# A change to a kernel

A Trainium2 kernel in raw Bass for eight cores. Each change is traced through the code before it is run; then its result is given, and at the end why.

## The inputs

From the reference program:

~~~python
D_MODEL = 1024
BATCH = 1
SEQ = 256
DEPTH = 1
PLE_DIM = 256
MOBA_HEADS = 8
MOBA_HEAD_DIM = 64
MOBA_BLOCK = 256
MOBA_TOPK = 3
MOBA_Q_CHUNK = 32
ROPE_THETA = 500000.0
PARTIAL_ROT = MOBA_HEAD_DIM // 4
MOBA_W = MOBA_HEADS * MOBA_HEAD_DIM
MLA_HEADS = 8
MLA_Q_LORA = 512
MLA_KV_LORA = 256
MLA_NOPE = 64
MLA_ROPE = 32
MLA_V = 64
MLA_QK = MLA_NOPE + MLA_ROPE
MLA_ROPE_THETA = 10000.0
ATTN_Q_BLOCK = 128
PEER_HEADS = 8
PEER_N_KEYS = 128
PEER_N_EXPERTS = PEER_N_KEYS * PEER_N_KEYS
PEER_KEY_DIM = 256
PEER_TOPK = 16
PEER_TOKEN_CHUNK = 128
N_BRANCH = 2
IN_SPLITS = [MOBA_W, 2 * MOBA_W, 3 * MOBA_W, 3 * MOBA_W + MLA_Q_LORA,
             3 * MOBA_W + MLA_Q_LORA + MLA_KV_LORA,
             3 * MOBA_W + MLA_Q_LORA + MLA_KV_LORA + MLA_ROPE,
             3 * MOBA_W + MLA_Q_LORA + MLA_KV_LORA + MLA_ROPE + D_MODEL]
IN_COLS = 3 * MOBA_W + MLA_Q_LORA + MLA_KV_LORA + MLA_ROPE + N_BRANCH * D_MODEL
DEEPNORM_ALPHA = (2.0 * DEPTH) ** 0.25
NEG_INF = -1e30
def setup_inputs(seed: int = 0) -> dict:
    key = jax.random.key(seed)
    ks = jax.random.split(key, 24)
    f32 = jnp.float32
    L, D = DEPTH, D_MODEL
    def nrm(k, shape, scale):
        return jax.random.normal(k, shape, f32) * scale
    return {
        "x": nrm(ks[0], (BATCH, SEQ, D), 1.0),
        "p": nrm(ks[1], (DEPTH, BATCH, SEQ, PLE_DIM), 1.0),
        "w_in": nrm(ks[2], (L, D, IN_COLS), D ** -0.5),
        "b_gates": nrm(ks[3], (L, N_BRANCH, D), 0.02),
        "mla_q_norm": 1.0 + nrm(ks[4], (L, MLA_Q_LORA), 0.02),
        "w_q_up": nrm(ks[5], (L, MLA_Q_LORA, MLA_HEADS * MLA_QK), MLA_Q_LORA ** -0.5),
        "mla_kv_norm": 1.0 + nrm(ks[6], (L, MLA_KV_LORA), 0.02),
        "w_kv_up": nrm(ks[7], (L, MLA_KV_LORA, MLA_HEADS * (MLA_NOPE + MLA_V)), MLA_KV_LORA ** -0.5),
        "w_branch_moba": nrm(ks[8], (L, MOBA_W, D), MOBA_W ** -0.5),
        "w_branch_mla": nrm(ks[9], (L, MLA_HEADS * MLA_V, D), (MLA_HEADS * MLA_V) ** -0.5),
        "w_out": nrm(ks[10], (L, D, D), D ** -0.5 * DEEPNORM_BETA),
        "ln1_g": 1.0 + nrm(ks[11], (L, D), 0.02),
        "ln1_b": nrm(ks[12], (L, D), 0.02),
        "peer_w_q": nrm(ks[13], (L, D, PEER_HEADS * PEER_KEY_DIM), D ** -0.5),
        "peer_sub_keys": nrm(ks[14], (L, PEER_HEADS, 2, PEER_N_KEYS, PEER_KEY_DIM // 2), (PEER_KEY_DIM // 2) ** -0.5),
        "peer_u": nrm(ks[15], (L, PEER_N_EXPERTS, D), D ** -0.5),
        "peer_v": nrm(ks[16], (L, PEER_N_EXPERTS, D), DEEPNORM_BETA),
        "w_ple_proj": nrm(ks[17], (L, PLE_DIM, D), PLE_DIM ** -0.5 * DEEPNORM_BETA),
        "w_ple_gate": nrm(ks[18], (L, D, D), D ** -0.5),
        "b_ple_gate": nrm(ks[19], (L, D), 0.02),
        "ln2_g": 1.0 + nrm(ks[20], (L, D), 0.02),
        "ln2_b": nrm(ks[21], (L, D), 0.02),
    }
def setup_inputs(seed=0):
    import zlib
    import numpy as np
    out = dict(_drawn_inputs(seed))
    spreads = {}
    factors = {'b_gates': 8.0,
     'mla_q_norm': 7.383,
     'mla_kv_norm': 5.68,
     'b_ple_gate': 30.446,
     'ln2_g': 8.792,
     'ln2_b': 8.126}
    for name, (base, spread) in spreads.items():
        noise = np.random.default_rng([zlib.crc32(name.encode()), seed]).standard_normal(out[name].shape)
        drawn = base * np.exp(spread * noise) if base else spread * noise
        out[name] = __import__('jax').numpy.asarray(drawn.astype(out[name].dtype))
    for name, factor in factors.items():
        out[name] = (out[name] * factor).astype(out[name].dtype)
    return out
~~~

## The kernel

This version passes the check below. Parts that the changes do not touch are left out, as marked.

~~~python
from contextlib import ExitStack
import numpy as np
import concourse.bass as bass
from concourse import mybir
CORES = 8
P = 128
D = 1024
T = 256
NT = T // P
KD = D // P
TC = T // CORES
Q = P // TC
DQ = D // Q
KQ = DQ // P
H = 8
DH = 64
ROT = DH // 4
QLORA, KVLORA, ROPE = 512, 256, 32
DQK = DH + ROPE
W = H * DH
Q0, K0, V0, CQ0, CKV0 = 0, W, 2 * W, 3 * W, 3 * W + QLORA
GATE0 = CKV0 + KVLORA + ROPE
CKR = KVLORA + ROPE
KL, KK, KW = QLORA // P, KVLORA // P, W // P
PH, NK, DKH, TK = 8, 128, 128, 16
HP = 2 * PH
HQ = HP // Q
PLE = 256
KP = PLE // P
EXPERTS = NK * NK
GATHERS = PH * TK // Q
SLOTS = 8
LATE = 2
EXPERTS_FROM = (0, TK // 2, TK)
PLE_EARLY = 3
WE = 4
HALVES = 2
HC = DQ // HALVES
PROJ_BANKS = (2, 6)
ROUTE_BANKS = ((4, 5, 6), (0, 1, 3))
ALPHA = 2.0 ** 0.25
LN_EPS, RMS_EPS = 1e-5, 1e-6
NEG = -1e30
LOWEST = -3.0e38
# ... lines 45 to 47 left out
ALU = mybir.AluOpType
ACT = mybir.ActivationFunctionType
AX_X = mybir.AxisListType.X
M_ID, M_TOK, M_IOTA, M_COLS = 0, P, P + TC, P + TC + TK
HEAD = KD * (T + CKR)
C_POS, C_ROPE = 0, 1
ROPE_W = ROT + ROPE
OWN = NT
C_QN = C_ROPE + (NT + 1) * ROPE_W
C_KVN = C_QN + KL
C_P = C_KVN + KK
C_COLS = C_P + KP * TC
R_GATE, R_LN1, R_PLE, R_LN2 = 0, 2, 4, 5
ROWS = 7
R_POS, R_SEL = ROWS * DQ, ROWS * DQ + T
ROW_CHUNKS = R_SEL // 512
KB = 1024
class Steps:
    def __init__(self, sem):
        self.sem = sem
        self.n = 0
    def done(self, ins):
        ins.then_inc(self.sem, 1)
        self.n += 1
    def wait(self, eng):
        eng.wait_ge(self.sem, self.n)
def memory(nc):
    m = {}
    base = -(-nc.sbuf_base // 32) * 32
    def put(name, shape, off, dt=F32):
        m[name] = nc.alloc_sbuf_tensor_at(name, shape, dt, offset=base + off)
        return off + -(-int(np.prod(shape[1:])) * 4 // 32) * 32
    a, b, c, d = 0, 32 * KB, 64 * KB, 84 * KB
    o = put("w_k", [P, KD, W], a)
    o = put("w_v", [P, KD, W], o)
    assert o <= b
    put("w_br", [P, 2 * KW, D], a)
    put("pwq1", [P, KD, D], a)
    o = put("w_q", [P, KD, W], b)
    o = put("w_cq", [P, KD, QLORA], o)
    assert o <= c
    put("w_gate1", [P, KD, D], b)
    put("pwq0", [P, KD, D], b)
    o = put("w_q_up", [P, KL, H * DQK], c)
    o = put("w_kv_up", [P, KK, 2 * W], o)
    assert o <= d
    o = put("subk", [P, HP, NK], c)
    put("w_ple_proj", [P, HALVES * KP, Q * HC], o)
    put("w_gate0", [P, KD, D], d)
    put("w_out1", [P, KD // 2, D], d)
    put("w_ple_gate", [P, KD, D], d)
    for s in range(SLOTS):
        half = SLOTS // 2
        put(f"uv{s}", [P, 2 * D], (b if s < half else a) + s % half * 2 * D * 4)
    o = put("made", [P, M_COLS], d + 32 * KB)
    o = put("steps", [P, P], o, I32)
    o = put("turns", [P, TC], o, I32)
    o = put("count", [P, TK], o, I32)
    o = put("rows", [P, ROWS, DQ], o)
    o = put("mask", [P, T], o)
    o = put("x_own", [P, DQ], o)
# ... lines 109 to 121 left out
    t = put("yT", [P, 2, P], t)
    t = put("sig", [P, 2, DQ], t)
    assert t <= keys + NT * W * 4
    r = put("pq", [P, HQ, DKH], keys)
# ... lines 126 to 172 left out
    o = put("hT", [P, KQ, P], o)
    o = put("w_out0", [P, KD // 2, D], o)
    assert base + o <= nc.sbuf_usable_end, (base + o, nc.sbuf_usable_end)
    head = m["head"][:, 0:HEAD].rearrange("p (k d) -> p k d", k=KD)
    m["xT"], m["w_ckv"], m["consts"] = head[:, :, 0:T], head[:, :, T:T + CKR], m["head"][:, HEAD:HEAD + C_COLS]
    return m
WIDE = ("w_k", "w_q", "w_v", "w_cq", "w_gate0", "w_gate1", "w_br", "w_out", "pwq0", "pwq1")
BLOCKS = ("w_ple_gate", "w_ple_proj")
GAP = 1024
HEAD_PARTS = (0, HEAD // 2, HEAD + C_COLS)
PIECES = {"head": 2, "rows4": 1, "w_k": 2, "w_q": 1, "w_v": 2, "w_cq": 1, "w_kv_up": 1, "w_q_up": 1,
          "w_gate0": 1, "w_gate1": 1, "w_br": 2, "w_out0": 2, "w_out1": 2, "subk": 1, "pwq0": 4, "pwq1": 4, "w_ple_gate": KD,
          "w_ple_proj": HALVES * KP}
SIGNALS = (
    "rows_full rows_ready x_own_full x_own_ready ckv_full k_full q_full cq_full cq_mean_full v_full ckvT_full krT_full kT_full qT_full cqT_full qup_full knT_full "
    "vm_full gate_full qmT_full scores_full probsT_full y_full yT_full branch_full mergedT_full mix_full mean_full "
    "var_full hT_full hrep_full pq_full pqT_full sims_full proj_full rT_full logits_full mean2_full var2_full "
    "ckv_squared cq_squared k_copied q_copied cq_copied krT_ready kT_ready qz_ready v_ready knT_ready vm_ready "
    "qm_split sig_ready probs_ready probsT_ready yT_ready mergedT_ready hT_ready hrep_ready pq_ready pqT_ready "
    "ckv_root cq_root std_ready std2_ready centred bias2_ready gate_exp gelu_ready ple_sig rT_even rT_odd "
    "zeroed steps_made consts_made ckv_ready k_roped q_roped ckvT_ready cqT_ready qm_roped nmax_ready gate_biased y_ready merged_ready "
    "mean_part var_part h_ready experts_ready gate_in dot_ready diag_ready r_ready mean2_part var2_part out_ready "
    "late_experts_ready out_written values_done dve_step").split()
def rope(nc, dve, dv, src, dst, tmp, table, heads, rot, done):
    half = rot // 2
    cos = table[:, 0:half].unsqueeze(1).to_broadcast([P, heads, half])
    sin = table[:, half:rot].unsqueeze(1).to_broadcast([P, heads, half])
    a, b = (tmp[:, i, 0:heads * rot].rearrange("p (h d) -> p h d", d=rot) for i in range(2))
    for part in (slice(0, half), slice(half, rot)):
        dv.done(nc.vector.tensor_tensor(a[:, :, part], src[:, :, part], cos, ALU.mult))
    dv.done(nc.vector.scalar_tensor_tensor(out=b[:, :, 0:half], in0=src[:, :, half:rot], scalar=-1.0, in1=sin, op0=ALU.mult,
                                           op1=ALU.mult))
    dv.done(nc.vector.tensor_tensor(b[:, :, half:rot], src[:, :, 0:half], sin, ALU.mult))
    dv.wait(dve)
    done.done(nc.vector.tensor_tensor(dst, a, b, ALU.add))
    done.wait(dve)
def program(nc, io):
# ... lines 210 to 213 left out
    pT = m["consts"][:, C_P:C_P + KP * TC].rearrange("p (k t) -> p k t", k=KP)
    rows, small = m["rows"], m["small"]
    ss, rs = small[:, 0:NT], small[:, NT:2 * NT]
    cq_ss, cq_rs = small[:, 4:5], small[:, 5:6]
    mx, nmx, den, rden = (small[:, 8 + 4 * i:12 + 4 * i] for i in range(4))
    sums, squares, root = (small[:, 32 + 2 * i:34 + 2 * i] for i in range(3))
    sums2, squares2, mean_neg, var_bias = small[:, 74:76], small[:, 76:78], small[:, 78:79], small[:, 79:80]
    nbest, total, inverse = small[:, 64:66], small[:, 66:68], small[:, 68:70]
    warm, rms_eps, ln_eps = small[:, 70:72], small[:, 72:73], small[:, 73:74]
    with ExitStack() as ctx:
        ps = [ctx.enter_context(nc.psum_tensor(f"bank{b}", [P, 512], F32)) for b in range(8)]
        s = {n: ctx.enter_context(nc.semaphore(n)) for n in SIGNALS}
        loaded = {n: [ctx.enter_context(nc.semaphore(f"{n}_piece{i}_in")) for i in range(count)] for n, count in PIECES.items()}
        v_in = [ctx.enter_context(nc.semaphore(f"late_v{i}_in")) for i in range(LATE)]
        uv_in = [ctx.enter_context(nc.semaphore(f"uv_slot{i}_in")) for i in range(SLOTS)]
        block = ctx.enter_context(nc.Block())
        def tile(bank, c, a, b):
            return ps[bank][c * TC:(c + 1) * TC, a:b]
        def cut(x, c):
            return x[:, c * TC:(c + 1) * TC]
        def arrived(eng, name, k=0):
            steps = m[name].shape[1] // PIECES[name]
            if k % steps == 0:
                eng.wait_ge(loaded[name][k // steps], 16)
        @block.sync
        def _(sp):
            def load(name, pieces=None):
                steps = m[name].shape[1] // PIECES[name]
                for i in range(PIECES[name]) if pieces is None else pieces:
                    k = slice(i * steps, (i + 1) * steps)
                    sp.dma_start(m[name][:, k], io[name][:, k]).then_inc(loaded[name][i], 16)
            for i in range(PIECES["head"]):
                part = slice(HEAD_PARTS[i], HEAD_PARTS[i + 1])
                sp.dma_start(m["head"][:, part], io["head"][:, part]).then_inc(loaded["head"][i], 16)
            for name in ("rows4", "w_k", "w_q", "w_cq", "w_v", "w_kv_up", "w_q_up", "w_gate0"):
                load(name)
            sp.wait_ge(s["cq_full"], 1)
            load("w_gate1")
            sp.wait_ge(s["v_full"], 1)
            load("w_br")
            load("w_out0")
            sp.wait_ge(s["qup_full"], 1)
            sp.wait_ge(s["vm_full"], NT)
            load("subk")
            sp.wait_ge(s["gate_full"], 1)
            load("w_out1")
            sp.wait_ge(s["gate_full"], 2)
            load("pwq0")
            sp.wait_ge(s["branch_full"], 2)
            load("pwq1")
            sp.wait_ge(s["mix_full"], 1)
            load("w_ple_gate", range(PLE_EARLY))
            sp.wait_ge(s["out_ready"], 1)
            sp.dma_start(io["out"], m["y_out"][:]).then_inc(s["out_written"], 16)
            sp.wait_ge(s["out_written"], 16)
        @block.gpsimd
        def _(pool):
            def gather(dst, table, index, arrived):
                pool.indirect_dma_start(out=dst, out_offset=None, in_=table, in_offset=bass.IndirectOffsetOnAxis(ap=index, axis=0)
                                        ).then_inc(arrived, 16)
            nc.gpsimd.iota(m["steps"][:], pattern=[[-1, P]], base=0, channel_multiplier=1)
            nc.gpsimd.iota(m["count"][:], pattern=[[1, TK]], base=0, channel_multiplier=0).then_inc(s["steps_made"], 1)
            for g in range(GATHERS - LATE):
                if g in EXPERTS_FROM:
                    pool.wait_ge(s["experts_ready"], EXPERTS_FROM.index(g) + 1)
                if g >= SLOTS:
                    pool.wait_ge(s["values_done"], g - SLOTS + 1)
                else:
                    pool.wait_ge(s["pq_full"], g // (SLOTS // 2) + 1)
                gather(m[f"uv{g % SLOTS}"][:], io["uv"], m["expert"][:, g:g + 1], uv_in[g % SLOTS])
            halves = io["uv"].rearrange("e (w d) -> (e w) d", w=2)
            pool.wait_ge(s["late_experts_ready"], 1)
            for w in range(2):
                for i in range(LATE):
                    g = GATHERS - LATE + i
                    pool.wait_ge(s["values_done"], g - SLOTS + 1)
                    gather(m[f"uv{g % SLOTS}"][:, w * D:(w + 1) * D], halves, m["half_row"][:, w, i:i + 1],
                           (uv_in[g % SLOTS], v_in[i])[w])
            for k in range(PLE_EARLY, KD):
                pool.dma_start(m["w_ple_gate"][:, k], io["w_ple_gate"][:, k]).then_inc(loaded["w_ple_gate"][k], 16)
            for k in range(HALVES * KP):
                pool.dma_start(m["w_ple_proj"][:, k], io["w_ple_proj"][:, k]).then_inc(loaded["w_ple_proj"][k], 16)
        @block.tensor
        def _(pe):
            def all_tokens(name, bank, full):
                cols = m[name].shape[2]
                for k in range(KD):
                    arrived(pe, name, k)
                    for n in range(NT):
                        last = nc.tensor.matmul(ps[bank + n][:, 0:cols], m["xT"][:, k, n * P:(n + 1) * P],
                                                m[name][:, k, :], start=(k == 0), stop=(k == KD - 1))
                last.then_inc(full, 1)
            def quartered(bank, at, cols, stationary, name, first=True, begin=0, steps=None, final=True):
                steps = m[name].shape[1] if steps is None else steps
                for k in range(steps):
                    arrived(pe, name, begin + k)
                    for c in range(Q):
                        last = nc.tensor.matmul(tile(bank, c, at, at + cols), stationary(k),
                                                m[name][:, begin + k, c * cols:(c + 1) * cols],
                                                start=(first and k == 0), stop=(final and k == steps - 1))
                return last
            def turn(bank, at, x, width=P):
                return nc.tensor.transpose(ps[bank][0:width, at:at + P], x, ident)
            own = lambda k: m["xT"][:, k, 0:TC]
            of = lambda x: lambda k: cut(m[x][:, k % KQ, :], k // KQ)
            for k in range(KD):
                if k % (KD // PIECES["head"]) == 0:
                    pe.wait_ge(loaded["head"][k // (KD // PIECES["head"])], 16)
                for n in range(NT):
                    last = nc.tensor.matmul(ps[n][:, 0:CKR], m["xT"][:, k, n * P:(n + 1) * P], m["w_ckv"][:, k, :],
                                            start=(k == 0), stop=(k == KD - 1))
            last.then_inc(s["ckv_full"], 1)
            arrived(pe, "rows4")
            for i in range(ROW_CHUNKS):
                nc.tensor.matmul(ps[4 + i][:, :], m["rows4"][:, R_SEL:R_SEL + P], m["rows4"][:, i * 512:(i + 1) * 512],
                                 start=True, stop=True).then_inc(s["rows_full"], 1)
            all_tokens("w_k", 2, s["k_full"])
            pe.wait_ge(s["consts_made"], 1)
            for k in range(KD):
                c, i = divmod(k, KQ)
                last = nc.tensor.matmul(tile(7, c, i * P, (i + 1) * P), own(k), ident, start=True, stop=True)
            last.then_inc(s["x_own_full"], 1)
            pe.wait_ge(s["ckv_ready"], NT)
            for k in range(KK):
                for n in range(NT):
                    last = turn(0, (k * NT + n) * P, m["ckv"][:, n, k * P:(k + 1) * P])
            last.then_inc(s["ckvT_full"], 1)
            for n in range(NT):
                last = turn(1, n * P, m["ckv"][:, n, KVLORA:CKR], ROPE)
            last.then_inc(s["krT_full"], 1)
            quartered(6, 0, P, own, "w_q").then_inc(s["q_full"], 1)
            pe.wait_ge(s["x_own_ready"], 1)
            quartered(7, 0, P, own, "w_cq").then_inc(s["cq_full"], 1)
            for n in range(NT):
                pe.wait_ge(s["k_roped"], n + 1)
                for c in range(KW):
                    last = turn(2 + n, c * P, m["k"][:, n, c * P:(c + 1) * P])
                last.then_inc(s["kT_full"], 1)
            pe.wait_ge(s["cq_copied"], 1)
            turn(7, P, m["cq"][:]).then_inc(s["cqT_full"], 1)
            pe.wait_ge(s["q_roped"], 1)
            turn(6, P, m["q"][:]).then_inc(s["qT_full"], 1)
            all_tokens("w_v", 4, s["v_full"])
            pe.wait_ge(s["kT_ready"], NT)
            pe.wait_ge(s["cq_squared"], 1)
            nc.tensor.matmul(ps[3][:, 0:1], m["avg"][:], cq_ss, start=True, stop=True).then_inc(s["cq_mean_full"], 1)
            arrived(pe, "w_kv_up")
            pe.wait_ge(s["ckvT_ready"], 1)
            pe.wait_ge(s["krT_ready"], 1)
            for c in range(KW):
                for k in range(KK):
                    last = nc.tensor.matmul(ps[c // 2][:, c % 2 * T:(c % 2 + 1) * T],
                                            m["w_kv_up"][:, k, c * P:(c + 1) * P], m["ckvT"][:, k, :],
                                            start=(k == 0), stop=(k == KK - 1))
                if c % 2:
                    last.then_inc(s["knT_full"], 1)
            pe.wait_ge(s["cq_root"], 1)
            for n in range(NT):
                for k in range(KK):
                    last = nc.tensor.matmul(ps[2 + n][:, 0:W], m["ckvT"][:, k, n * P:(n + 1) * P],
                                            m["w_kv_up"][:, k, W:2 * W], start=(k == 0), stop=(k == KK - 1))
                last.then_inc(s["vm_full"], 1)
            pe.wait_ge(s["cqT_ready"], 1)
            quartered(7, 2 * P, 2 * DQK, lambda k: cut(m["cqT"], k), "w_q_up").then_inc(s["qup_full"], 1)
            pe.wait_ge(s["qz_ready"], 1)
            pe.wait_ge(s["v_ready"], NT)
            for e in range(2):
                for c in range(Q):
                    last = nc.tensor.matmul(tile(4, c, e * T, (e + 1) * T), cut(m["qz"][:, e, :], c), m["kT"][:, c, :],
                                            start=True, stop=True)
            last.then_inc(s["scores_full"], 1)
            pe.wait_ge(s["vm_ready"], NT)
            quartered(2, 0, DQ, own, "w_gate0").then_inc(s["gate_full"], 1)
            pe.wait_ge(s["qm_roped"], 2)
            turn(7, 0, m["qm"][:, 0:P])
            for e in range(2):
                last = turn(7, (1 + e) * P, m["qm"][:, P + e * ROPE:P + (e + 1) * ROPE], ROPE)
            last.then_inc(s["qmT_full"], 1)
            pe.wait_ge(s["qm_split"], 1)
            pe.wait_ge(s["knT_ready"], 2)
            for e in range(2):
                for c in range(Q):
                    nc.tensor.matmul(tile(5, c, e * T, (e + 1) * T), cut(m["qnz"][:, e, :], c), m["knT"][:, c, :],
                                     start=True, stop=False)
                    last = nc.tensor.matmul(tile(5, c, e * T, (e + 1) * T), cut(m["qrT"][:, e, :], c), m["krT"][:],
                                            start=False, stop=True)
            last.then_inc(s["scores_full"], 1)
            for b in range(2):
                pe.wait_ge(s["probs_ready"], 2 * b + 2)
                for e in range(2):
                    for n in range(NT):
                        last = turn(6 + b, (e * NT + n) * P, m["probs"][:, 2 * b + e, n * P:(n + 1) * P])
                last.then_inc(s["probsT_full"], 1)
            quartered(3, 0, DQ, own, "w_gate1").then_inc(s["gate_full"], 1)
            for b, values in enumerate(("v", "vm")):
                pe.wait_ge(s["probsT_ready"], b + 1)
                for e in range(2):
                    for n in range(NT):
                        for c in range(Q):
                            h = 2 * c + e
                            last = nc.tensor.matmul(tile(b, c, e * DH, (e + 1) * DH), cut(m["probsT"][:, 2 * b + e, n, :], c),
                                                    m[values][:, n, h * DH:(h + 1) * DH], start=(n == 0), stop=(n == NT - 1))
                last.then_inc(s["y_full"], 1)
            for b in range(2):
                pe.wait_ge(s["y_ready"], 2 * b + 2)
                turn(b, P, m["y"][:, b, :]).then_inc(s["yT_full"], 1)
            for b in range(2):
                pe.wait_ge(s["yT_ready"], b + 1)
                quartered(4 + b, 0, DQ, lambda k: cut(m["yT"][:, b, :], k), "w_br", begin=b * KW, steps=KW).then_inc(s["branch_full"], 1)
            pe.wait_ge(s["merged_ready"], 1)
            for i in range(KQ):
                last = turn(6, i * P, m["z"][:, i * P:(i + 1) * P])
            last.then_inc(s["mergedT_full"], 1)
            pe.wait_ge(s["mergedT_ready"], 1)
            quartered(7, 0, DQ, of("mergedT"), "w_out0", final=False)
            quartered(7, 0, DQ, lambda k: of("mergedT")(KD // 2 + k), "w_out1", first=False).then_inc(s["mix_full"], 1)
            pe.wait_ge(s["mean_part"], 1)
            nc.tensor.matmul(ps[0][:, 0:1], m["avg"][:], sums[:, 0:1], start=True, stop=True).then_inc(s["mean_full"], 1)
            pe.wait_ge(s["var_part"], 1)
            nc.tensor.matmul(ps[0][:, 2:3], m["avg"][:], squares[:, 0:1], start=True, stop=True).then_inc(s["var_full"], 1)
            pe.wait_ge(s["h_ready"], 1)
            for i in range(KQ):
                last = turn(1, i * P, m["h"][:, i * P:(i + 1) * P])
            last.then_inc(s["hT_full"], 1)
            def repeat(c):
                nc.tensor.matmul(ps[(2, 7)[c // 2]][:, c % 2 * DQ:(c % 2 + 1) * DQ], m["select"][:, c].rearrange("p j t -> p (j t)"),
                                 m["h"][:], start=True, stop=True).then_inc(s["hrep_full"], 1)
            repeat(0)
            pe.wait_ge(s["hT_ready"], 1)
            for e, (pq, turned, sims) in enumerate(ROUTE_BANKS):
                quartered(pq, 0, 2 * DKH, of("hT"), f"pwq{e}").then_inc(s["pq_full"], 1)
                pe.wait_ge(s["pq_ready"], e + 1)
                for i in range(2):
# ... lines 447 to 460 left out
            for c in range(Q):
                nc.tensor.matmul(tile(4, c, 0, DQ), cut(ident, c), rows[:, R_PLE, :], start=True, stop=False)
            for g in range(GATHERS):
                pe.wait_ge(s["diag_ready"], g + 1)
# ... lines 465 to 475 left out
            pe.wait_ge(s["rT_odd"], 1)
            quartered(4, 0, DQ, of("rT"), "w_ple_gate", first=False).then_inc(s["logits_full"], 1)
            for i in range(HALVES):
                for k in range(KP):
# ... lines 480 to 485 left out
            for i in range(HALVES):
                first, final = i == 0, i == HALVES - 1
                pe.wait_ge(s["mean2_part"], i + 1)
                mean = nc.tensor.matmul(ps[0][:, 0:1], m["avg"][:], sums2[:, i:i + 1], start=first, stop=final)
                if final:
                    mean.then_inc(s["mean2_full"], 1)
                pe.wait_ge(s["var2_part"], i + 1)
                square = nc.tensor.matmul(ps[3][:, 0:1], m["avg"][:], squares2[:, i:i + 1], start=first, stop=final)
            square.then_inc(s["var2_full"], 1)
        @block.scalar
        def _(act):
            def copy(dst, src):
                return nc.scalar.activation(dst, src, ACT.Copy)
            def spread(i, z, centred, var_part, var_full, std_ready):
                nc.scalar.activation(warm[:, 0:1], ident[:, 0:1], ACT.Sqrt)
                act.wait_ge(centred, 1)
                nc.scalar.activation(m["squared"][:], z, ACT.Square, accum_out=squares[:, i:i + 1]).then_inc(var_part, 1)
                act.wait_ge(var_full, 1)
                nc.scalar.activation(root[:, i:i + 1], ps[0][:, 2:3], ACT.Sqrt, bias=ln_eps).then_inc(std_ready, 1)
            act.wait_ge(s["ckv_full"], 1)
            for n in range(NT):
                nc.scalar.activation(m["sig"][:, n, :], ps[n][:, 0:KVLORA], ACT.Square,
                                     accum_out=ss[:, n:n + 1]).then_inc(s["ckv_squared"], 1)
            act.wait_ge(s["zeroed"], 1)
            act.wait_ge(s["ckv_squared"], NT)
            nc.scalar.activation(rs, ss, ACT.Sqrt, bias=rms_eps, scale=1.0 / KVLORA).then_inc(s["ckv_root"], 1)
            for i in range(ROW_CHUNKS):
                act.wait_ge(s["rows_full"], i + 1)
                chunk = rows[:].rearrange("p r d -> p (r d)")[:, i * 512:min((i + 1) * 512, ROWS * DQ)]
                copy(chunk, ps[4 + i][:, 0:chunk.shape[1]]).then_inc(s["rows_ready"], 1)
            act.wait_ge(s["k_full"], 1)
# ... lines 517 to 532 left out
            for e in range(2):
                r = slice(e * DH, (e + 1) * DH)
                last = copy(m["qz"][r, e, :], ps[6][r, P:2 * P])
            last.then_inc(s["qz_ready"], 1)
            act.wait_ge(s["v_full"], 1)
            for n in range(NT):
# ... lines 539 to 544 left out
            for n in range(NT):
                act.wait_ge(s["vm_full"], n + 1)
                copy(m["vm"][:, n, :], ps[2 + n][:, 0:W]).then_inc(s["vm_ready"], 1)
            act.wait_ge(s["qmT_full"], 1)
            for e in range(2):
# ... lines 550 to 562 left out
            for b in range(2):
                act.wait_ge(s["gate_biased"], b + 1)
                nc.scalar.activation(m["sig"][:, b, :], m["sig"][:, b, :], ACT.Sigmoid).then_inc(s["sig_ready"], 1)
            act.wait_ge(s["mergedT_full"], 1)
            copy(m["mergedT"][:].rearrange("p i t -> p (i t)"), ps[6][:, 0:DQ]).then_inc(s["mergedT_ready"], 1)
# ... lines 568 to 601 left out
        def _(dve):
            dv = Steps(s["dve_step"])
            ckv_ready, k_roped, q_roped, qm_roped = (Steps(x) for x in (s["ckv_ready"], s["k_roped"], s["q_roped"], s["qm_roped"]))
            def table(which, rot):
                o = C_ROPE + which * ROPE_W + (0 if rot == ROT else ROT)
                return m["consts"][:, o:o + rot]
            def scale_and_shift(i, z, gain, std_ready, out, done):
                dv.done(nc.vector.tensor_tensor(out, z, rows[:, gain, :], ALU.mult))
                dve.wait_ge(std_ready, 1)
                dv.done(nc.vector.reciprocal(root[:, i:i + 1], root[:, i:i + 1]))
                dv.wait(dve)
                nc.vector.scalar_tensor_tensor(out=out, in0=out, scalar=root[:, i:i + 1], in1=rows[:, gain + 1, :],
                                               op0=ALU.mult, op1=ALU.add).then_inc(done, 1)
            nc.vector.memset(rms_eps, RMS_EPS)
            nc.vector.memset(ln_eps, LN_EPS)
# ... lines 617 to 619 left out
            dve.wait_ge(s["steps_made"], 1)
            dv.done(nc.vector.tensor_scalar(ident, m["steps"][:], 0, None, ALU.is_equal))
            dv.done(nc.vector.tensor_copy(iota16, m["count"][:]))
            dv.done(nc.vector.tensor_scalar(m["turns"][:], m["steps"][:, 0:TC], TC - 1, None, ALU.bitwise_and))
            dv.wait(dve)
            dv.done(nc.vector.tensor_scalar(tok, m["turns"][:], 0, None, ALU.is_equal))
            dv.wait(dve)
            nc.vector.tensor_copy(m["select"][:], ident.rearrange("p (c t) -> p c t", c=Q).unsqueeze(2).to_broadcast([P, Q, Q, TC]))
            nc.vector.tensor_scalar(m["avg"][:].rearrange("p (j t) -> p j t", j=Q), tok.unsqueeze(1).to_broadcast([P, Q, TC]),
                                    1.0 / D, None, ALU.mult)
            dve.wait_ge(loaded["head"][1], 16)
            dve.wait_ge(s["rows_ready"], ROW_CHUNKS)
            nc.vector.tensor_scalar(m["mask"][:], ps[3 + ROW_CHUNKS][:, R_POS % 512:R_POS % 512 + T],
                                    m["consts"][:, C_POS:C_POS + 1], NEG, ALU.is_gt, ALU.mult).then_inc(s["consts_made"], 1)
            dve.wait_ge(s["ckv_root"], 1)
            dv.done(nc.vector.reciprocal(rs, rs))
            dv.wait(dve)
            for n in range(NT):
                dv.done(nc.vector.tensor_scalar(m["ckv"][:, n, 0:KVLORA], ps[n][:, 0:KVLORA], rs[:, n:n + 1], None, ALU.mult))
                rope(nc, dve, dv, ps[n][:, KVLORA:CKR].unsqueeze(1), m["ckv"][:, n, KVLORA:CKR].unsqueeze(1), m["rope_tmp"],
                     table(n, ROPE), 1, ROPE, ckv_ready)
            for n in range(NT):
                dve.wait_ge(s["k_copied"], n + 1)
                x = m["k"][:, n, :].rearrange("p (h d) -> p h d", d=DH)[:, :, 0:ROT]
                rope(nc, dve, dv, x, x, m["rope_tmp"], table(n, ROT), H, ROT, k_roped)
            dve.wait_ge(s["ckvT_full"], 1)
            nc.vector.tensor_tensor(m["ckvT"][:], ps[0][:, :].rearrange("p (k t) -> p k t", t=T),
                                    m["consts"][:, C_KVN:C_KVN + KK].unsqueeze(2).to_broadcast([P, KK, T]),
                                    ALU.mult).then_inc(s["ckvT_ready"], 1)
            dve.wait_ge(s["q_copied"], 1)
            x = m["q"][:].rearrange("p (h d) -> p h d", d=DH)[:, :, 0:ROT]
            rope(nc, dve, dv, x, x, m["rope_tmp"], table(OWN, ROT), 2, ROT, q_roped)
            dve.wait_ge(s["cq_root"], 1)
            dv.done(nc.vector.reciprocal(cq_rs, cq_rs))
            dve.wait_ge(s["cqT_full"], 1)
            nc.vector.tensor_tensor(m["cqT"][:].rearrange("p (c t) -> p c t", c=Q),
                                    ps[7][:, P:2 * P].rearrange("p (c t) -> p c t", c=Q),
                                    m["consts"][:, C_QN:C_QN + KL].unsqueeze(2).to_broadcast([P, KL, TC]),
                                    ALU.mult).then_inc(s["cqT_ready"], 1)
            dv.wait(dve)
            dve.wait_ge(s["qup_full"], 1)
            qm_roped.done(nc.vector.tensor_scalar(m["qm"][:], ps[7][:, 2 * P:2 * P + 2 * DQK], cq_rs, None, ALU.mult))
            qm_roped.wait(dve)
            x = m["qm"][:, P:2 * DQK].rearrange("p (e d) -> p e d", e=2)
            rope(nc, dve, dv, x, x, m["rope_tmp"], table(OWN, ROPE), 2, ROPE, qm_roped)
            for i in range(4):
                b, e = divmod(i, 2)
                dve.wait_ge(s["scores_full"], b + 1)
                dv.done(nc.vector.tensor_tensor_reduce(
                    out=m["probs"][:, i, :], in0=ps[4 + b][:, e * T:(e + 1) * T], in1=m["mask"][:],
                    scale=(DH ** -0.5, DQK ** -0.5)[b], scalar=LOWEST, op0=ALU.add, op1=ALU.max, accum_out=mx[:, i:i + 1]))
                dv.wait(dve)
                nc.vector.tensor_scalar(nmx[:, i:i + 1], mx[:, i:i + 1], -1.0, None, ALU.mult).then_inc(s["nmax_ready"], 1)
            dve.wait_ge(s["gate_full"], 1)
            nc.vector.tensor_tensor(m["sig"][:, 0, :], ps[2][:, 0:DQ], rows[:, R_GATE, :], ALU.add).then_inc(s["gate_biased"], 1)
            dve.wait_ge(s["probs_ready"], 4)
            dv.done(nc.vector.reciprocal(rden, den))
            dv.wait(dve)
            for b in range(2):
                dve.wait_ge(s["y_full"], b + 1)
                for e in range(2):
                    i = 2 * b + e
                    nc.vector.tensor_scalar(m["y"][:, b, e * DH:(e + 1) * DH], ps[b][:, e * DH:(e + 1) * DH],
                                            rden[:, i:i + 1], None, ALU.mult).then_inc(s["y_ready"], 1)
            dve.wait_ge(s["gate_full"], 2)
            nc.vector.tensor_tensor(m["sig"][:, 1, :], ps[3][:, 0:DQ], rows[:, R_GATE + 1, :], ALU.add).then_inc(s["gate_biased"], 1)
            for b in range(2):
                dve.wait_ge(s["sig_ready"], b + 1)
                dve.wait_ge(s["branch_full"], b + 1)
                dv.done(nc.vector.tensor_tensor(m["sig"][:, b, :], ps[4 + b][:, 0:DQ], m["sig"][:, b, :], ALU.mult))
            dv.wait(dve)
            nc.vector.tensor_tensor(m["z"][:], m["sig"][:, 0, :], m["sig"][:, 1, :], ALU.add).then_inc(s["merged_ready"], 1)
            dve.wait_ge(s["mix_full"], 1)
            nc.vector.scalar_tensor_tensor(out=m["z"][:], in0=m["x_own"][:], scalar=ALPHA, in1=ps[7][:, 0:DQ], op0=ALU.mult,
                                           op1=ALU.add, accum_out=sums[:, 0:1]).then_inc(s["mean_part"], 1)
            dve.wait_ge(s["mean_full"], 1)
            nc.vector.tensor_scalar(m["z"][:], m["z"][:], ps[0][:, 0:1], None, ALU.subtract).then_inc(s["centred"], 1)
            dve.wait_ge(s["centred"], 1)
            scale_and_shift(0, m["z"][:], R_LN1, s["std_ready"], m["h"][:], s["h_ready"])
            def top16(pairs):
                for src, _, vals, _ in pairs:
                    dv.done(nc.vector.max(vals[:, 0:8], src))
                dv.wait(dve)
                for src, rest, vals, idx in pairs:
                    dv.done(nc.vector.match_replace(rest, vals[:, 0:8], src, LOWEST))
                    dv.done(nc.vector.max_index(idx[:, 0:8], vals[:, 0:8], src))
                dv.wait(dve)
                for _, rest, vals, _ in pairs:
                    dv.done(nc.vector.max(vals[:, 8:16], rest))
                dv.wait(dve)
                for _, rest, vals, idx in pairs:
                    dv.done(nc.vector.max_index(idx[:, 8:16], vals[:, 8:16], rest))
                dv.wait(dve)
            def name_experts(e, lo, hi):
# ... lines 714 to 725 left out
                dv.wait(dve)
                dv.done(nc.vector.tensor_reduce(m["key"][:, e, :, these], eq, AX_X, ALU.add))
                dv.wait(dve)
                nc.vector.scalar_tensor_tensor(out=m["expert"][:, e * TK + lo:e * TK + hi], in0=m["key"][:, e, 0, these],
                                               scalar=float(NK), in1=m["key"][:, e, 1, these], op0=ALU.mult,
                                               op1=ALU.add).then_inc(s["experts_ready"], 1)
            for e in range(2):
                dve.wait_ge(s["sims_full"], e + 1)
# ... lines 734 to 738 left out
                dv.done(nc.vector.tensor_tensor(m["cand"][:, e, :].rearrange("p (a b) -> p a b", a=TK),
                                                m["topv"][:, 2 * e, :].unsqueeze(2).to_broadcast(grid),
                                                m["topv"][:, 2 * e + 1, :].unsqueeze(1).to_broadcast(grid), ALU.add))
                dv.wait(dve)
                cand, cand2, best, bpos = m["cand"][:, e, :], m["cand2"][:, e, :], m["best"][:, e, :], m["bpos"][:, e, :]
# ... lines 744 to 758 left out
            dv.done(nc.vector.scalar_tensor_tensor(out=m["expert_last"][:], in0=m["key"][:, 1, 0, last], scalar=float(NK),
                                                   in1=m["key"][:, 1, 1, last], op0=ALU.mult, op1=ALU.add))
            dv.wait(dve)
            dv.done(nc.vector.tensor_scalar(m["half_row"][:, 0, :], m["expert_last"][:], 2.0, None, ALU.mult))
            nc.vector.tensor_scalar(m["half_row"][:, 1, :], m["expert_last"][:], 2.0, 1.0, ALU.mult,
                                    ALU.add).then_inc(s["late_experts_ready"], 1)
            nc.vector.tensor_scalar(nbest, m["best"][:, :, 0], -1.0, None, ALU.mult).then_inc(s["gate_in"], 1)
            dve.wait_ge(s["gate_exp"], 1)
# ... lines 767 to 772 left out
            def diagonal(g):
                dve.wait_ge(s["gelu_ready"], g + 1)
                if g >= WE:
                    dve.wait_ge(s["values_done"], g - WE + 1)
                nc.vector.tensor_scalar(m["w_diag"][:, g % WE, :], tok, m["act_gelu"][:, g:g + 1], m["gates"][:, g:g + 1],
                                        ALU.mult, ALU.mult).then_inc(s["diag_ready"], 1)
# ... lines 779 to 790 left out
            nc.vector.scalar_tensor_tensor(out=m["r"][:], in0=m["h"][:], scalar=ALPHA, in1=ps[7][:, 0:DQ],
                                           op0=ALU.mult, op1=ALU.add).then_inc(s["r_ready"], 1)
            dve.wait_ge(s["rT_full"], 2)
            nc.vector.tensor_copy(m["rT"][:, 1, :], ps[5][:, 0:P]).then_inc(s["rT_odd"], 1)
            dve.wait_ge(s["ple_sig"], 1)
            dve.wait_ge(s["r_ready"], 1)
            for i in range(HALVES):
# ... lines 798 to 801 left out
                nc.vector.scalar_tensor_tensor(out=m["z2"][:, half], in0=m["z2"][:, half], scalar=1.0, in1=m["r"][:, half],
                                               op0=ALU.mult, op1=ALU.add, accum_out=sums2[:, i:i + 1]).then_inc(s["mean2_part"], 1)
            dve.wait_ge(s["mean2_full"], 1)
            dv.done(nc.vector.tensor_scalar(mean_neg, ps[0][:, 0:1], -1.0, None, ALU.mult))
            dv.wait(dve)
            nc.vector.scalar_tensor_tensor(out=var_bias, in0=ps[0][:, 0:1], scalar=mean_neg, in1=ln_eps, op0=ALU.mult,
                                           op1=ALU.add).then_inc(s["bias2_ready"], 1)
            dve.wait_ge(s["mean2_part"], HALVES)
            dv.done(nc.vector.scalar_tensor_tensor(out=m["y_out"][:], in0=m["z2"][:], scalar=ps[0][:, 0:1], in1=rows[:, R_LN2, :],
                                                   op0=ALU.subtract, op1=ALU.mult))
            dve.wait_ge(s["std2_ready"], 1)
            dv.done(nc.vector.reciprocal(root[:, 1:2], root[:, 1:2]))
            dv.wait(dve)
            nc.vector.scalar_tensor_tensor(out=m["y_out"][:], in0=m["y_out"][:], scalar=root[:, 1:2], in1=rows[:, R_LN2 + 1, :],
                                           op0=ALU.mult, op1=ALU.add).then_inc(s["out_ready"], 1)
def token_order(core):
    return np.roll(np.arange(T), -core * TC)
def constants(core):
    c = np.zeros((P, C_P), np.float32)
    order = token_order(core)
    own = np.tile(order[:TC], Q)
    c[:, C_POS] = own
    for n, pos in enumerate([order[:P], order[P:], own]):
        o = C_ROPE + n * ROPE_W
        for rot, theta in ((ROT, 500000.0), (ROPE, 10000.0)):
# ... lines 827 to 832 left out
def kernel(**inputs):
# ... lines 834 to 836 left out
    def tall(w):
        return w.reshape(-1, P, w.shape[1]).transpose(1, 0, 2)
# ... lines 839 to 841 left out
    kv_up = i["w_kv_up"][0].reshape(KVLORA, H, 2, DH).transpose(0, 2, 1, 3)
    pwq = tall(i["peer_w_q"][0]).reshape(P, KD, Q, 2, 2 * DKH)
    ple_proj = tall(i["w_ple_proj"][0]).reshape(P, KP, Q, HALVES, HC).transpose(0, 3, 1, 2, 4)
    row = [i["b_gates"][0][0], i["b_gates"][0][1]] + [i[n][0] for n in ("ln1_g", "ln1_b", "b_ple_gate", "ln2_g", "ln2_b")]
    shared = {
# ... lines 847 to 849 left out
        "w_v": tall(w_in[:, V0:V0 + W]),
        "w_gate0": tall(w_in[:, GATE0:GATE0 + D]),
        "w_gate1": tall(w_in[:, GATE0 + D:GATE0 + 2 * D]),
        "w_q_up": tall(q_up.reshape(QLORA, H * DQK)),
        "w_kv_up": tall(kv_up.reshape(KVLORA, 2 * W)),
        "w_br": np.concatenate([tall(i["w_branch_moba"][0]), tall(i["w_branch_mla"][0])], axis=1),
        "w_out": tall(i["w_out"][0]),
        "pwq0": pwq[:, :, :, 0].reshape(P, KD, D),
        "pwq1": pwq[:, :, :, 1].reshape(P, KD, D),
        "subk": i["peer_sub_keys"][0].reshape(HP, NK, DKH).transpose(2, 0, 1),
        "w_ple_proj": ple_proj.reshape(P, HALVES * KP, Q * HC),
        "w_ple_gate": tall(i["w_ple_gate"][0]),
        "uv": np.concatenate([i["peer_u"][0], i["peer_v"][0]], axis=1),
    }
    rows = np.stack(row).reshape(ROWS, Q, DQ).transpose(1, 0, 2).reshape(Q, ROWS * DQ)
    groups = np.repeat(np.eye(Q, dtype=np.float32), TC, axis=1)
    norms = [i["mla_q_norm"][0].reshape(KL, P).T, i["mla_kv_norm"][0].reshape(KK, P).T]
# ... lines 867 to 873 left out
    for core in range(CORES):
# ... lines 875 to 878 left out
        own = {"head": np.concatenate([head, const, tall(i["p"][0, 0][t].T).reshape(P, KP * TC)], axis=1),
               "rows4": np.concatenate([rows, np.tile(token_order(core).astype(np.float32), (Q, 1)), groups], axis=1)}
        feeds.append({f"{n}_dram": np.ascontiguousarray(a) for n, a in {**shared, **own}.items()})
    nc = bacc.Bacc("TRN2", target_bir_lowering=False, num_devices=1)
    io = {}
    for name, a in feeds[0].items():
# ... lines 885 to 887 left out
        ap = nc.dram_tensor(name, a.shape, mybir.dt.from_np(a.dtype), kind="ExternalInput").ap()
# ... lines 889 to 893 left out
    for half in range(2):
        io[f"w_out{half}"] = io["w_out"][:, half * KD // 2:(half + 1) * KD // 2]
    io["out"] = nc.dram_tensor("out_dram", (P, DQ), F32, kind="ExternalOutput").ap()
    program(nc, io)
# ... lines 898 to 901 left out
~~~

## The check

Each version is built for the chip and then run in the instruction-level simulator with its race detector on. The run must end, and the outputs must be finite and agree with the reference within bounds. A version can fail by a data race, a semaphore race, a deadlock, NaN or inf, wrong values, a read of memory that it has not written, or a refusal by the build. The simulator fills memory that was never written with NaN and refuses most reads of bytes that still belong to an earlier tile.

## Change 1, to the kernel above

~~~diff
--- before.py
+++ after.py
@@ -249,9 +249,9 @@
                 load(name)
             sp.wait_ge(s["cq_full"], 1)
             load("w_gate1")
+            load("w_out0")
             sp.wait_ge(s["v_full"], 1)
             load("w_br")
-            load("w_out0")
             sp.wait_ge(s["qup_full"], 1)
             sp.wait_ge(s["vm_full"], NT)
             load("subk")
@@ -354,6 +354,8 @@
             pe.wait_ge(s["q_roped"], 1)
             turn(6, P, m["q"][:]).then_inc(s["qT_full"], 1)
             all_tokens("w_v", 4, s["v_full"])
+            pe.wait_ge(s["qz_ready"], 1)
+            quartered(6, 2 * P, DQ, own, "w_gate0").then_inc(s["gate_full"], 1)
             pe.wait_ge(s["kT_ready"], NT)
             pe.wait_ge(s["cq_squared"], 1)
             nc.tensor.matmul(ps[3][:, 0:1], m["avg"][:], cq_ss, start=True, stop=True).then_inc(s["cq_mean_full"], 1)
@@ -382,13 +384,13 @@
                     last = nc.tensor.matmul(tile(4, c, e * T, (e + 1) * T), cut(m["qz"][:, e, :], c), m["kT"][:, c, :],
                                             start=True, stop=True)
             last.then_inc(s["scores_full"], 1)
-            pe.wait_ge(s["vm_ready"], NT)
-            quartered(2, 0, DQ, own, "w_gate0").then_inc(s["gate_full"], 1)
             pe.wait_ge(s["qm_roped"], 2)
             turn(7, 0, m["qm"][:, 0:P])
             for e in range(2):
                 last = turn(7, (1 + e) * P, m["qm"][:, P + e * ROPE:P + (e + 1) * ROPE], ROPE)
             last.then_inc(s["qmT_full"], 1)
+            pe.wait_ge(s["vm_ready"], NT)
+            quartered(3, 0, DQ, own, "w_gate1", steps=KD // 2, final=False)
             pe.wait_ge(s["qm_split"], 1)
             pe.wait_ge(s["knT_ready"], 2)
             for e in range(2):
@@ -398,13 +400,15 @@
                     last = nc.tensor.matmul(tile(5, c, e * T, (e + 1) * T), cut(m["qrT"][:, e, :], c), m["krT"][:],
                                             start=False, stop=True)
             last.then_inc(s["scores_full"], 1)
+            quartered(3, 0, DQ, lambda k: own(KD // 2 + k), "w_gate1", first=False, begin=KD // 2,
+                      steps=KD // 2).then_inc(s["gate_full"], 1)
+            pe.wait_ge(s["gate_biased"], 1)
             for b in range(2):
                 pe.wait_ge(s["probs_ready"], 2 * b + 2)
                 for e in range(2):
                     for n in range(NT):
                         last = turn(6 + b, (e * NT + n) * P, m["probs"][:, 2 * b + e, n * P:(n + 1) * P])
                 last.then_inc(s["probsT_full"], 1)
-            quartered(3, 0, DQ, own, "w_gate1").then_inc(s["gate_full"], 1)
             for b, values in enumerate(("v", "vm")):
                 pe.wait_ge(s["probsT_ready"], b + 1)
                 for e in range(2):
@@ -662,6 +666,8 @@
             qm_roped.wait(dve)
             x = m["qm"][:, P:2 * DQK].rearrange("p (e d) -> p e d", e=2)
             rope(nc, dve, dv, x, x, m["rope_tmp"], table(OWN, ROPE), 2, ROPE, qm_roped)
+            dve.wait_ge(s["gate_full"], 1)
+            nc.vector.tensor_tensor(m["sig"][:, 0, :], ps[6][:, 2 * P:2 * P + DQ], rows[:, R_GATE, :], ALU.add).then_inc(s["gate_biased"], 1)
             for i in range(4):
                 b, e = divmod(i, 2)
                 dve.wait_ge(s["scores_full"], b + 1)
@@ -670,8 +676,6 @@
                     scale=(DH ** -0.5, DQK ** -0.5)[b], scalar=LOWEST, op0=ALU.add, op1=ALU.max, accum_out=mx[:, i:i + 1]))
                 dv.wait(dve)
                 nc.vector.tensor_scalar(nmx[:, i:i + 1], mx[:, i:i + 1], -1.0, None, ALU.mult).then_inc(s["nmax_ready"], 1)
-            dve.wait_ge(s["gate_full"], 1)
-            nc.vector.tensor_tensor(m["sig"][:, 0, :], ps[2][:, 0:DQ], rows[:, R_GATE, :], ALU.add).then_inc(s["gate_biased"], 1)
             dve.wait_ge(s["probs_ready"], 4)
             dv.done(nc.vector.reciprocal(rden, den))
             dv.wait(dve)
~~~

### Trace

1. The diff, in order.
 - SP: the load of `w_out0` moves from after `w_br` (behind `v_full`) to after `w_gate1` (behind `cq_full`).
 - PE: gate 0 moves up to just after `w_v`, behind a new wait `qz_ready` >= 1, into bank 6 columns 256:512. It was in bank 2.
 - PE: the old gate 0 is removed. `vm_ready` moves below the `qm` turns, before k 0..3 of `w_gate1` in bank 3, left open.
 - PE: k 4..7 of `w_gate1` follow the second scores, then a new wait `gate_biased` >= 1. The old gate 1 block goes.
 - DVE: the `gate_full` wait and the bias add into `sig[:, 0]` move before the scores loop and read bank 6.

2. Does `w_out0` land on live bytes? It is placed after `hT` at the top offset, 4*1024*4 = 16 KiB, before the end assert. The regions between are partly left out. `w_k`, `w_v`, `w_q` and `w_cq` all sit below 64 KiB + 32 KiB of the layout. No printed tensor shares its offset; an alias in the unseen lines is not judged. Its semaphore keeps two increments of 16, one per piece.

3. Gate 0 operands. `w_gate0` is in the first load list, with no wait on PE, and has its own place at `d`. Output is `tile(6, c, 256, 512)`: 256 fp32, ending exactly at the 2 KiB bank's end. `start=True` clears written-bits over the bank in each quadrant, but q (0:128) and qT (128:256) are finished results, and data is kept.

4. Is anyone reading bank 6 when gate 0 writes? The qT readers are the two ACT copies from `ps[6][r, P:2P]`; the last increments `qz_ready`, and PE waits for it. ScalarE's queue is strict FIFO. The q copy precedes `q_roped`, on which the turn already waited. Row chunk 2, also in bank 6, was copied before that. Closed.

5. Could the `qz_ready` wait deadlock? ACT needs `qT_full`, issued before it. The danger is ACT waiting for `cq_mean_full`, now issued after gate 0, ahead of the qz copies. The cq root is in left-out lines, either 517 to 532 or 539 to 544. The printed order does not decide it. DVE needs only `cq_root` after `q_roped`, and PE only before vm, so neither forces an early root. No printed line forms a cycle.

6. DVE order: `qup_full`, rope, `gate_full` >= 1, bias. PE increments `gate_full` before `w_q_up`, so the wait is already met. `scores_full` 1 depends on nothing behind the bias.

7. Is `sig[:, 0]` free so early? `y`/`yT`/`sig` lie over the keys area (4096 bytes): `assert t <= keys + NT * W * 4`. The last reads of `k` are the PE turns with `kT_full`, earlier in PE program order than gate 0. MATMULs complete in order, so `gate_full` 1 covers them. ACT's early Square scratch in `sig` and its k copies precede `k_roped`.

8. Bank 6 next: `turn(6, ...)` for `probsT` overwrites 0:512. DVE's read of 256:512 increments `gate_biased`, and PE waits for 1. The second increment comes from the same engine, later and behind `gate_full` 2, so it cannot stand in for the first. ACT's probsT read follows `probsT_full`.

9. Gate 1: `vm_ready` = 2 means ACT has left banks 2 and 3. First part: k 0..3, start at 0, no stop. Between come only bank 5 matmuls, which clear no bits in bank 3. Second part: begin 4, stationary `own(4..7)`, start False, stop at k = 3. `arrived` has 8 steps per piece; k = 0 waits, 4..7 need no wait. All eight terms are summed once. DVE reads bank 3 only after `gate_full` 2.

10. The `qm` turns lost the preceding `vm_ready` wait. They write bank 7 columns 0:384. Readers there were the ACT copy and square (`cq_copied`, `cq_squared`, both waited), DVE's cqT read and the `qm` scale; the latter two are covered by `qm_roped` 2. ACT finishes vm independently of `qmT_full`, so no cycle.

11. Loads keyed on gates: `w_out1` at `d` overwrites `w_gate0` after `gate_full` 1; `pwq0` at `b` overwrites `w_gate1` after `gate_full` 2, which now ends with the second half. Both increments follow the last read. The bias add has one PSUM input and one SBUF input, legal for VectorE.

12. Weighing: the riskiest new access is gate 0 in bank 6, closed by `qz_ready` before and `gate_biased` after. The remaining doubt is the unseen place of the cq root on ACT (hang) and any hidden alias of `w_out0`. The forecast is a pass.

Verdict before the run: it passes the check (chance of passing: 86 in 100).

### Result

The version passed the check. It also gave the right result on a Trainium2 chip.

## Why change 1 passed

A near version failed with a data race:

~~~text
PsumBankConflict: PSUM bank conflict (core 0): PE WRITE(bank6) and the earlier Activation READ(bank6) both use PSUM bank 6, partitions 0-31, and nothing orders them: the earlier instruction is Activation instruction #17 and engine PE is only synchronized with Activation instructions through #14.
Prior Instruction I-1138 : ACT Activation wait:S[qT_full]>=1 out=[dt.float32@qz_120_set:[[256, 64], [1, 128]]] in=[dt.float32@bank6_set+128:[[512, 64], [1, 128]], 0, 1, 0] func=ActivationFunctionType.Copy 
[cut]
~~~

From that version to this one:

~~~diff
--- before.py
+++ after.py
@@ -355,4 +355,5 @@
             turn(6, P, m["q"][:]).then_inc(s["qT_full"], 1)
             all_tokens("w_v", 4, s["v_full"])
+            pe.wait_ge(s["qz_ready"], 1)
             quartered(6, 2 * P, DQ, own, "w_gate0").then_inc(s["gate_full"], 1)
             pe.wait_ge(s["kT_ready"], NT)
~~~

The place most likely to break is the new home of gate 0. `quartered(6, 2 * P, DQ, own, "w_gate0")` writes columns 256:512 of bank 6, while the two scalar copies `copy(m["qz"][r, e, :], ps[6][r, P:2 * P])` read columns 128:256 of the same bank. Disjoint columns do not help: the Trainium skill's PSUM page says that two engines on one bank and quadrant collide at any address.

PE's own `qT_full` turn releases those copies, so PE can reach gate 0 before they finish. The line `pe.wait_ge(s["qz_ready"], 1)` closes this, because the increment sits on the second copy and the scalar queue is strict FIFO.

The near version differs by that line alone. Its message names a PE write to bank 6 against an Activation Copy, I-1138, waiting on `qT_full`, reading `bank6_set+128` over 64 partitions and writing `qz`. That is the e = 0 copy. PE was synchronized with Activation only through #14, and the copy is #17.

The finished q columns survive gate 0's `start=True`, which clears written-bits and not data; the copies are done by then in any case.

The trace in hindsight. The forecast was right, and step 4 decided it with the true line. Step 2 says "Its semaphore keeps two increments of 16, one per piece"; `w_out0` has two semaphores, one per piece, and each gets one increment of 16. Step 3 says `w_gate0` "has its own place at `d`"; `w_out1` and `w_ple_gate` are put at `d` too, as step 11 partly uses. Neither changes the outcome. Step 5 rested on left-out scalar lines for the cq root, and step 2 on unseen layout lines. The pass settles both doubts for this version: no hang from the earlier `qz_ready` wait, and no harmful alias of `w_out0` in the simulator. The stated chip run also gave the right result.

To carry over. When a matmul moves into unused columns of a PSUM bank, check that every other engine's earlier accesses to that bank and quadrant are finished before it, here by a wait on the last reader's own increment.
